# A change to a kernel

A Trainium2 kernel in Tile for eight cores. Each change is traced through the code before it is run; then its result is given, and at the end why.

## The inputs

From the reference program:

~~~python
D_MODEL = 1024
BATCH = 1
SEQ = 512
DEPTH = 1
CHUNK = 64
D_MIX = D_MODEL
RET_WIDTH = D_MIX // 2
RET_HEADS = 4
RET_HEAD_DIM = RET_WIDTH // RET_HEADS
POOL_WIDTH = D_MIX - RET_WIDTH
POOL_WINDOWS = (2, 4, 8, 16)
POOL_GROUPS = len(POOL_WINDOWS)
POOL_GROUP_WIDTH = POOL_WIDTH // POOL_GROUPS
D_IN = 4 * RET_WIDTH + POOL_WIDTH
ROPE_BASE = 10000.0
N_EXPERTS = 32
TOP_K = 4
D_FF_EXPERT = D_MODEL
SWIGLU_LIMIT = 7.0
SWIGLU_ALPHA = 1.702
MOE_BLOCK = 128
EPS = 1e-6
kernel_name = "hybrid_retention_pool_moe_block"
_drawn_inputs = setup_float32
def setup_float32(seed: int = 0) -> dict:
    key = jax.random.key(0)
    ks = jax.random.split(key, 16)
    f32 = jnp.float32
    L, E, D, F = DEPTH, N_EXPERTS, D_MODEL, D_FF_EXPERT
    return {
        "x": jax.random.normal(ks[0], (BATCH, SEQ, D), f32),
        "norm_mix_w": 1.0 + 0.02 * jax.random.normal(ks[1], (L, D), f32),
        "w_in": jax.random.normal(ks[2], (L, D, D_IN), f32) * D ** -0.5,
        "ret_norm_w": 1.0 + 0.02 * jax.random.normal(ks[3], (L, RET_WIDTH), f32),
        "w_pool": jax.random.normal(ks[4], (L, POOL_GROUPS, POOL_GROUP_WIDTH, POOL_GROUP_WIDTH), f32) * POOL_GROUP_WIDTH ** -0.5,
        "pool_scale": 1.0 + 0.02 * jax.random.normal(ks[5], (L, POOL_WIDTH), f32),
        "w_out": jax.random.normal(ks[6], (L, D_MIX, D), f32) * D_MIX ** -0.5,
        "norm_ffn_w": 1.0 + 0.02 * jax.random.normal(ks[7], (L, D), f32),
        "w_router": jax.random.normal(ks[8], (L, D, E), f32) * D ** -0.5,
        "b_router": 0.01 * jax.random.normal(ks[9], (L, E), f32),
        "w_gu": jax.random.normal(ks[10], (L, E, D, 2 * F), f32) * D ** -0.5,
        "b_gu": 0.02 * jax.random.normal(ks[11], (L, E, 2 * F), f32),
        "w_down": jax.random.normal(ks[12], (L, E, F, D), f32) * F ** -0.5,
        "b_down": 0.02 * jax.random.normal(ks[13], (L, E, D), f32),
        "norm_final_w": 1.0 + 0.02 * jax.random.normal(ks[14], (D,), f32),
    }
def setup_float32(seed=0):
    import zlib
    import numpy as np
    out = dict(_drawn_inputs(seed))
    spreads = {}
    factors = {'ret_norm_w': 3.325, 'b_gu': 6.197, 'b_down': 7.044, 'norm_final_w': 2.87}
    for name, (base, spread) in spreads.items():
        noise = np.random.default_rng([zlib.crc32(name.encode()), seed]).standard_normal(out[name].shape)
        drawn = base * np.exp(spread * noise) if base else spread * noise
        out[name] = __import__('jax').numpy.asarray(drawn.astype(out[name].dtype))
    for name, factor in factors.items():
        out[name] = (out[name] * factor).astype(out[name].dtype)
    return out
def setup_inputs():
    return {k: jnp.asarray(v).astype(jnp.bfloat16) for k, v in setup_float32(0).items()}
~~~

## The kernel

This version passes the check below. Parts that the changes do not touch are left out, as marked.

~~~python
import numpy as np
import ml_dtypes
from concourse import bass, mybir
from concourse.libnrt import PhysicalAddress, get_dma_mask_from_physical, logical_to_physical_core_id
BF = mybir.dt.bfloat16
H16 = mybir.dt.float16
I32 = mybir.dt.int32
F32 = mybir.dt.float32
AF = mybir.ActivationFunctionType
OP = mybir.AluOpType
G8 = [list(range(8))]
EPS = 1e-6
CAP = 104
NWU, NWD, NW2 = 14, 8, 8
DEPTH = 4
def input_shard_spec():
    e8 = ("core_a", "core_b", "hbm")
    return {
        "w_gu": (None, e8, None, None),
        "b_gu": (None, e8, None),
        "w_down": (None, e8, None, None),
    }
def _tables():
    half = 64
    inv = 10000.0 ** (-np.arange(half) / half)
    rope = np.zeros((2, 128, 2, 512), np.float32)
    mask = np.zeros((8, 128, 4, 256), np.float32)
    band = np.zeros((8, 128, 4, 128), np.float32)
    selx = np.zeros((8, 128, 2, 2, 2, 32), np.float32)
    for s in range(2):
        tok = np.concatenate([np.arange(256) + 256 * s, np.arange(256) + 256 * (1 - s)])
        ang = (tok[:, None].astype(np.float32) * inv[None, :].astype(np.float32)).astype(np.float64)
        c, sn = np.cos(ang).T, np.sin(ang).T
        rope[s, :64, 0] = c
        rope[s, 64:, 0] = c
        rope[s, :64, 1] = sn
        rope[s, 64:, 1] = -sn
    for pid in range(8):
        h, s = pid // 2, pid % 2
        gam = 1.0 - 2.0 ** (-5.0 - h)
        tok = np.concatenate([np.arange(256) + 256 * s, np.arange(256) + 256 * (1 - s)])
        m, n = tok[:, None], tok[None, :256]
        d = np.where(m // 64 <= n // 64, gam ** np.abs(n - m), 0.0) * 128 ** -0.5
        mask[pid] = d.reshape(4, 128, 256).transpose(1, 0, 2)
        w = (2, 4, 8, 16)[h]
        src = {0: 0, 1: 3, 2: 1, 3: 0}
        dst = {0: 0, 1: 0, 2: 1, 3: 1}
        for i in range(4):
            m = tok[src[i] * 128:src[i] * 128 + 128][:, None]
            n = tok[dst[i] * 128:dst[i] * 128 + 128][None, :]
            b = np.where((m <= n) & (m > n - w), 1.0 / np.minimum(n + 1, w), 0.0)
            band[pid, :, i] = b - (m == n)
        for sg in range(2):
            lh = 0 if sg == s else 1
            for a in range(2):
                for t in range(16):
                    selx[pid, t * 8 + pid, sg, lh, a, a * 16 + t] = 1.0
    k = np.arange(128)
    con = np.zeros((128, 7, 128), np.float32)
    con[:, 6] = (k[:, None] % 64 == k[None, :] % 64) / 1024.0
    con[:, 0] = np.eye(128)
    con[:, 1] = (k[:, None] <= k[None, :])
    con[:, 2] = np.arange(128)[None, :] + 1
    for r in range(8):
        for t in range(16):
            for a in range(2):
                con[r * 16 + t, 3, ((r % 2) * 2 + a) * 32 + a * 16 + t] = 1.0
            for j in range(4):
                con[r * 16 + t, 4 + j // 2, (j % 2) * 64 + j * 16 + t] = 1.0
    return rope[:, :64], mask, band, selx.reshape(8, 128, 8, 32), con
def kernel(tc, ins, outs):
    nc = tc.nc
    f16 = np.float16
    rope_np, mask_np, band_np, selx_np, con_np = _tables()
    rope_d = nc.inline_tensor(rope_np.astype(f16), "rope_t")
    mask_d = nc.inline_tensor(mask_np.astype(f16), "mask_t")
    band_d = nc.inline_tensor(band_np.astype(f16), "band_t")
    selx_d = nc.inline_tensor(selx_np.astype(f16), "selx_t")
    con_d = nc.inline_tensor(con_np.astype(f16), "con_t")
    pid = nc.partition_id()
    h = pid // 2
    s = pid % 2
    s1 = 1 - s
    x, w_in, w_out = ins["x"], ins["w_in"], ins["w_out"]
    out = outs[0]
    V, S, P_, TE = nc.vector, nc.scalar, nc.gpsimd, nc.tensor
    def after(inst, prev, why):
        tc.add_manual_dep(inst.ins, prev.ins.name, mybir.DependencyInfo(mybir.DependencyClass.Sync, mybir.DependencyReason.DATA), reason=why)
    with tc.sbuf_pool(name="cst", bufs=1) as cp, \
            tc.sbuf_pool(name="wu", bufs=NWU) as wup, \
            tc.sbuf_pool(name="wd", bufs=NWD) as wdp:
        def T(shape, dt, name):
            return cp.tile(shape, dt, name=name)
        pa_cm = tc.sbuf_pool(name="pa", bufs=1)
        ap = pa_cm.__enter__()
        def A(shape, dt, name):
            return ap.tile(shape, dt, name=name)
        xa = A([128, 4, 1024], BF, "xa")
        win = [A([128, 8, 128], BF, f"win{b}") for b in range(5)]
        con = T([128, 7, 128], H16, "con")
        ident, tri, iota = con[:, 0], con[:, 1], con[:, 2]
        identb = T([128, 128], BF, "identb")
        ones = T([128, 128], BF, "ones")
        inv128 = A([128, 128], BF, "inv128")
        hsum = T([128, 128], F32, "hsum")
        rope = A([128, 2, 512], H16, "rope")
        mask = A([128, 4, 256], H16, "mask")
        band = A([128, 4, 128], H16, "band")
        selx = A([128, 8, 32], H16, "selx")
        small = A([8, 128], BF, "small")
        small2 = A([2, 128], BF, "small2")
        bgr = A([64, 128], BF, "bgr")
        wpool = A([128, 128], BF, "wpool")
        wr = A([128, 8, 32], BF, "wr")
        br = A([1, 32], BF, "br")
        nrow = A([1, 2, 1024], BF, "nrow")
        wfn = A([128, 512], BF, "wfn")
        wfl = T([128, 512], BF, "wfl")
        bdn = T([32, 1024], BF, "bdn")
        wo = A([128, 2, 1024], BF, "wo")
        epsc = T([128, 1], F32, "epsc")
# ... lines 122 to 129 left out
        D = nc.sync.dma_start
        D2 = nc.scalar.dma_start
        def load_win(b):
            D(out=win[b][:], in_=w_in[0, :, bass.ds(h * 128 + b * 512, 128)].rearrange("(j p) c -> p j c", p=128))
        def load_x(t):
            st = s if t < 2 else s1
            D(out=xa[:, t], in_=x[0, bass.ds(st * 256 + (t % 2) * 128, 128), :])
        D(out=con[:, 0], in_=con_d[:, 0])
        D2(out=small[0:8, :], in_=ins["norm_mix_w"][0].rearrange("(a p) -> a p", p=128))
        D(out=con[:, 1:7], in_=con_d[:, 1:7])
        D(out=wr[:].rearrange("p (f c) n -> p f (c n)", f=2), in_=ins["w_router"][0].rearrange("(f p c) n -> p f (c n)", f=2, p=128))
        load_x(0)
        load_x(1)
        load_win(1)
        load_x(2)
        load_x(3)
        load_win(0)
        D(out=rope[0:64], in_=rope_d[bass.ds(s, 1)].rearrange("o p a t -> (o p) a t"))
        load_win(2)
        D(out=mask[:], in_=mask_d[bass.ds(pid, 1)].rearrange("o p a t -> (o p) a t"))
        load_win(4)
        load_win(3)
        D(out=band[:], in_=band_d[bass.ds(pid, 1)].rearrange("o p a t -> (o p) a t"))
        D(out=small2[0:1, :], in_=ins["pool_scale"][0:1, bass.ds(h * 128, 128)])
        D(out=small2[1:2, :], in_=ins["ret_norm_w"][0:1, bass.ds(h * 128, 128)])
        D(out=wpool[:], in_=ins["w_pool"][0, bass.ds(h, 1)].rearrange("o p t -> (o p) t"))
        for kd in range(2):
            D(out=wo[:, kd], in_=w_out[0, bass.ds(h * 128 + kd * 512, 128), :])
        D(out=selx[:], in_=selx_d[bass.ds(pid, 1)].rearrange("o p a t -> (o p) a t"))
        D(out=bdn[:], in_=ins["b_down"][0])
        def late_small():
            D(out=nrow[:, 0], in_=ins["norm_ffn_w"][0:1, :])
            D(out=nrow[:, 1], in_=ins["norm_final_w"][:].rearrange("(o c) -> o c", o=1))
            D(out=br[:], in_=ins["b_router"][0:1, :])
            D(out=bgr[:], in_=ins["b_gu"][0].rearrange("e (b p) -> (e b) p", p=128))
# ... lines 165 to 169 left out
        chain = []
        pools = {}
        def ring(kd, e, g, gl):
            i = g * 2 + gl
            return pools["late"] if (kd == "u" and ((e == 1 and i >= 6) or (e == 2 and i < NW2 - 2))) else wup
        def load(n):
            for _ in range(n):
                if not seq:
                    return
                kd, e, g, gl = seq.pop(0)
                if kd == "d":
                    t = wdp.tile([128, 2, 1024], BF, name="wd")
                    src = ins["w_down"][0, e, g * 256:g * 256 + 256, :].rearrange("(j p) c -> p j c", p=128)
                    wd[e, g] = t
                else:
                    t = ring(kd, e, g, gl).tile([128, 8, 256], BF, name="wu")
                    src = ins["w_gu"][0, e] if kd == "u" else ins["w_down"][0, e]
                    c0 = gl * 1024 + g * 256
                    src = src[:, c0:c0 + 256].rearrange("(j p) c -> p j c", p=128)
                    if kd == "u":
                        wu[e, g, gl] = t
                    else:
                        wd[e, g] = t
                nj = src.shape[1] // 2
                for b in range(2):
                    i = D(out=t[:, b * nj:b * nj + nj], in_=src[:, b * nj:b * nj + nj])
                    if len(chain) >= DEPTH:
                        after(i, chain[-DEPTH], "weight pacing")
                    chain.append(i)
# ... lines 199 to 201 left out
        mrec = T([128, 2, 1024], BF, "mrec")
        h2all = T([128, 4, 2, 512], H16, "h2all")
        gsel = T([128, 4, 4], H16, "gsel")
        rec = [T([128, 4, 256], BF, f"rec{q}") for q in range(4)]
        fall = [T([128, 8, 256], BF, f"fall{c}") for c in range(2)]
        for t in fall:
            P_.memset(t[:], 0.0)
        cm = tc.collective(replica_groups=G8, shared_outs=[t[:] for t in [mrec, h2all, gsel] + rec + fall], sems=9)
        cc = cm.__enter__()
        sems = cc.sems
        def bcast(n, dst, src, **kw):
            return cc.remote_dma_broadcast_einops(dst, src, remote_sem=sems[n], **kw)
        cols = T([128, 8], F32, "cols")
# ... lines 215 to 221 left out
        V.tensor_copy(out=identb[:], in_=ident)
# ... lines 223 to 226 left out
        banks = [pp.tile([128, 512], F32, name=f"bank{i}") for i in range(6)]
        if True:
# ... lines 229 to 231 left out
            def ps():
                turn[0] += 1
                return banks[turn[0] % 6]
            def tp(dt):
                return pt.tile([128, 512], F32, name="tp")[:].bitcast(dt)
            def heat(n, bank=5):
                for i in range(n):
                    TE.matmul(banks[bank][:], warm[:, 0:128], warm[:], start=True, stop=True)
# ... lines 240 to 243 left out
            TE.transpose(pc[:, 0:8], small[:], identb[0:8, 0:8])
            V.tensor_copy(out=cols[:], in_=pc[:, 0:8])
            xT = A([128, 8, 512], H16, "xT")
            ms = A([128, 4], F32, "ms")
            lnm = A([128, 4], F32, "lnm")
# ... lines 249 to 252 left out
            rrow = A([128, 256], F32, "rrow")
            ropeq = A([128, 2, 256], H16, "ropeq")
            tps = {}
            def square(t):
                S.activation(out=sqd[:], in_=xa[:, t], func=AF.Square, accum_out=ms[:, t:t + 1])
            def lnexp(sl):
                S.activation(out=lnm[:, sl], in_=ms[:, sl], func=AF.Ln, bias=epsc[:], scale=1.0 / 1024)
                S.activation(out=rstd[:, sl], in_=lnm[:, sl], func=AF.Exp, scale=-0.5)
                S.activation(out=rs2[:, sl], in_=lnm[:, sl], func=AF.Exp, scale=-1.0)
            def turn_x(t):
                tps[t] = tp(BF)
                for j in range(8):
                    TE.transpose(tps[t][:, j * 128:j * 128 + 128], xa[:, t, j * 128:j * 128 + 128], identb[:])
            def evac_x(t, eng):
                dst, src = xT[:, :, t * 128:t * 128 + 128], tps[t].rearrange("p (j c) -> p j c", j=8)
                if eng is V:
                    V.tensor_tensor(out=dst, in0=src, in1=cols[:].unsqueeze(2).broadcast_to([128, 8, 128]), op=OP.mult)
                else:
                    for j in range(8):
                        S.activation(out=dst[:, j], in_=src[:, j], func=AF.Copy, scale=cols[:, j:j + 1])
            def norm_rows():
                for i, dst in enumerate((wfn, wfl)):
                    acc = ps()
                    for hf in range(2):
                        TE.matmul(acc[hf * 64:hf * 64 + 64, :], ones[0:1, 0:64], nrow[:, i, hf * 512:hf * 512 + 512],
                                  start=True, stop=True, tile_position=(0, hf * 64))
                    S.copy(out=dst[:], in_=acc[:])
# ... lines 280 to 283 left out
            def proj_T(acc, b, c0, n):
                for j in range(8):
                    TE.matmul(acc[:, c0:c0 + n], win[b][:, j, :], xT[:, j, c0:c0 + n], start=j == 0, stop=j == 7)
            def rope_apply(acc, c0, n, dst, nm, rope=rope):
                c = A([128, n], F32, nm + "c")
                r = A([128, n], F32, nm + "s")
                sl = slice(c0, c0 + n)
                V.tensor_tensor(out=c[:], in0=acc[:, sl], in1=rope[:, 0, sl], op=OP.mult)
                V.tensor_tensor(out=r[0:64], in0=acc[64:128, sl], in1=rope[64:128, 1, sl], op=OP.mult)
                V.tensor_tensor(out=r[64:128], in0=acc[0:64, sl], in1=rope[0:64, 1, sl], op=OP.mult)
                V.tensor_tensor(out=dst, in0=c[:], in1=r[:], op=OP.add)
            def natural(acc, b, tiles):
                for t in tiles:
                    for j in range(8):
                        TE.matmul(acc[:, t * 128:t * 128 + 128], xT[:, j, t * 128:t * 128 + 128], win[b][:, j, :], start=j == 0, stop=j == 7)
# ... lines 299 to 303 left out
            mine = A([128, 2, 256], BF, "mine")
            pl = sqd[:, 768:1024]
            kacc, lacc, qacc, vacc, gacc, pacc = banks[0], banks[1], banks[2], banks[3], banks[4], banks[5]
            def score(m):
                acc = (banks[0], banks[1])[m % 2]
                TE.matmul(acc[:, 0:256], kT[:, m * 128:m * 128 + 128], qT[:], start=True, stop=True)
                V.scalar_tensor_tensor(out=sT[:, m], in0=acc[:, 0:256], scalar=rs2[:, m:m + 1], in1=mask[:, m], op0=OP.mult, op1=OP.mult)
            heat(6)
            for t in range(2):
                square(t)
                turn_x(t)
                heat(2)
                evac_x(t, V)
            lnexp(slice(0, 2))
            heat(2)
            proj_T(kacc, 1, 0, 256)
            turn_x(2)
            evac_x(2, S)
            turn_x(3)
            evac_x(3, V)
            for t in range(2):
                V.tensor_scalar(out=dg[:, t], in0=ident, scalar1=rstd[:, t:t + 1], scalar2=None, op0=OP.mult)
            rb = banks[4]
            for t in range(2):
                TE.matmul(rb[:, t * 128:t * 128 + 128], ones[:], dg[:, t], start=True, stop=True)
            S.copy(out=rope[64:128, 0], in_=rope[0:64, 0])
            S.activation(out=rope[64:128, 1], in_=rope[0:64, 1], func=AF.Copy, scale=-1.0)
            S.copy(out=rrow[:], in_=rb[:, 0:256])
            P_.tensor_tensor(out=ropeq[:], in0=rope[:, :, 0:256], in1=rrow[:].unsqueeze(1).broadcast_to([128, 2, 256]), op=OP.mult)
            square(2)
            square(3)
            lnexp(slice(2, 4))
            proj_T(qacc, 0, 0, 256)
            rope_apply(kacc, 0, 256, kT[:, 0:256], "k")
            proj_T(lacc, 1, 256, 256)
            rope_apply(qacc, 0, 256, qT[:], "q", ropeq)
            natural(vacc, 2, (0, 1, 2, 3))
            rope_apply(lacc, 256, 256, kT[:, 256:512], "l")
            S.copy(out=v[:].rearrange("p a b -> p (a b)"), in_=vacc[:])
            score(0)
            score(1)
            natural(pacc, 4, (0, 1, 3))
            for t in (0, 1, 3):
                S.activation(out=p[:, t], in_=pacc[:, t * 128:t * 128 + 128], func=AF.Copy, scale=rstd[:, t:t + 1])
            score(2)
            score(3)
            proj_T(gacc, 3, 0, 256)
            pc2 = tp(BF)
            TE.transpose(pc2[:, 0:2], small2[:], identb[0:2, 0:2])
# ... lines 353 to 355 left out
            oT = banks[2]
            for m in range(4):
                TE.matmul(oT[:, 0:256], v[:, m], sT[:, m], start=m == 0, stop=m == 3)
            pq = banks[3]
# ... lines 360 to 366 left out
            oms = banks[0]
            TE.matmul(oms[:, 0:256], inv128[:], osq, start=True, stop=True)
            pm = banks[1]
            TE.matmul(pm[:, 0:256], wpool[:], pl, start=True, stop=True)
            heat(4)
            S.activation(out=orr[:], in_=oms[:, 0:256], func=AF.Ln, bias=epsc[:])
# ... lines 373 to 378 left out
            par = A([128, 2, 1024], BF, "par")
            for a in range(2):
                for hf in range(2):
                    acc = banks[a * 2 + hf]
                    for kd in (1, 0):
                        TE.matmul(acc[:], mine[:, kd, a * 128:a * 128 + 128], wo[:, kd, hf * 512:hf * 512 + 512], start=kd == 1, stop=kd == 0)
                    if hf == 0:
                        S.copy(out=par[:, a, 0:512], in_=acc[:])
                    else:
                        V.tensor_copy(out=par[:, a, 512:1024], in_=acc[:])
            i = bcast(0, mrec[:], par[:], rearrange="R (t S) a f -> S (R t) a f", sizes={"S": 8})
            cc.wait_inc(sems[0], i, acquire=[mrec[:]])
            turn[0] = 3
            norm_rows()
# ... lines 393 to 403 left out
            for lh in range(2):
                for a in range(2):
                    for b, (hf, sg_) in enumerate(blocks):
                        TE.matmul(x1p[b * 32:b * 32 + 32, :], selx[:, sg_ * 4 + lh * 2 + a, :], xa[:, lh * 2 + a, hf * 512:hf * 512 + 512],
                                  start=lh + a == 0, stop=False, tile_position=(0, b * 32))
            for a in range(2):
                for b, (hf, sg_) in enumerate(blocks):
                    c0 = (sg_ * 2 + a) * 32
                    TE.matmul(x1p[b * 32:b * 32 + 32, :], con[:, 3, c0:c0 + 32], mrec[:, a, hf * 512:hf * 512 + 512],
                              start=False, stop=a == 1, tile_position=(0, b * 32))
# ... lines 414 to 450 left out
            ig = bcast(2, gsel[:], gates[:], rearrange="R (j p) (S e) -> S (R p) j e", sizes={"j": 4, "S": 8})
            cc.wait_inc(sems[2], ig, acquire=[gsel[:]])
            cc.wait_inc(sems[1], ih, acquire=[h2all[:]])
            heat(10)
            gt = tp(H16)
# ... lines 456 to 480 left out
        with tc.sbuf_pool(name="wu2", bufs=NW2) as wup2, tc.sbuf_pool(name="pb", bufs=2) as bp, tc.sbuf_pool(name="pt2", bufs=1) as ap2, \
# ... lines 482 to 486 left out
            def reg(e):
                n = TE.value_load(cnt[0:1, e:e + 1], min_val=1, max_val=CAP)
                regs[e] = TE.shape_register(e)
                TE.move_shape([regs[e]], [[(1, n)]])
            def dyn(apx, e):
                return apx.shape_from_register(regs[e]) if e in regs else apx
            onehot = {}
            def plan(e):
                Pm = bp.tile([128, 4, CAP], BF, name="P")
                V.tensor_tensor(out=Pm[:], in0=iota[:, 0:CAP].unsqueeze(1).broadcast_to([128, 4, CAP]),
                                in1=rank[:, :, e].unsqueeze(2).broadcast_to([128, 4, CAP]), op=OP.is_equal)
                Pg = bp.tile([128, 4, CAP], H16, name="Pg")
                P_.tensor_tensor(out=Pg[:], in0=Pm[:],
                                 in1=gsel[:, :, e].unsqueeze(2).broadcast_to([128, 4, CAP]), op=OP.mult)
                onehot[e] = (Pm, Pg)
            def select(e):
                Pm = onehot[e][0]
                xg = bp.tile([128, 8, CAP], BF, name="xg")
                for q in range(2):
                    acc = selp[q]
                    for kb in range(4):
                        for j in range(4):
                            TE.matmul(dyn(acc[:, kb * CAP:kb * CAP + CAP], e), h2all[:, j, q, kb * 128:kb * 128 + 128],
                                      dyn(Pm[:, j, :], e), start=j == 0, stop=j == 3)
                    S.copy(out=xg[:, q * 4:q * 4 + 4, :].rearrange("p a b -> p (a b)"), in_=acc[:, 0:4 * CAP])
                return xg
            def up_mm(e, g, xg, fill):
# ... lines 514 to 522 left out
                t4 = bp.tile([128, 4, CAP], BF, name="t4")
                sg_ = bp.tile([128, 2, CAP], BF, name="sig")
# ... lines 525 to 529 left out
            def up_mid(t4):
                V.tensor_scalar(out=t4[:, 2:4], in0=t4[:, 2:4], scalar1=8.0, scalar2=-6.0, op0=OP.min, op1=OP.max)
                V.tensor_tensor(out=t4[:, 2:4], in0=t4[:, 2:4], in1=t4[:, 0:2], op=OP.mult)
            def up(e, xg, fill):
                act = bp.tile([128, 8, CAP], BF, name="act")
                prev = None
                def flush():
                    pt4, psg, pg = prev
                    V.tensor_tensor(out=act[:, pg * 2:pg * 2 + 2, :], in0=pt4[:, 2:4], in1=psg[:], op=OP.mult)
# ... lines 539 to 548 left out
            def gtrans(e):
                Pg = onehot[e][1]
                gt_ = tp(H16)
                for j in range(4):
                    TE.transpose(gt_[0:CAP, j * 128:j * 128 + 128], Pg[:, j, :], ident)
                g_ = T([CAP, 4, 128], H16, f"GT{e}")
                S.copy(out=g_[:].rearrange("p a b -> p (a b)"), in_=gt_[0:CAP, 0:512])
                GT[e] = g_
            def down(e, act):
                yt = bp.tile([128, 8, CAP], BF, name="yt")
# ... lines 559 to 569 left out
            def ytrans(e, yt):
                yp = tp(BF)
                for db in range(8):
                    TE.transpose(yp[0:CAP, db * 128:db * 128 + 128], yt[:, db, :], identb[:])
                y = T([CAP, 1024], BF, f"y{e}")
                V.tensor_copy(out=y[:], in_=yp[0:CAP, :])
                Y[e] = y
            def scatter(n, es):
                hf, j = n // 4, n % 4
                acc = pt.tile([128, 512], F32, name="tp")
# ... lines 580 to 591 left out
            def where(q):
                hf, c = q // 2, q % 2
                return hf, slice(hf * 64, hf * 64 + 64), slice(c * 256, c * 256 + 256), fins[c]
            def pre(q):
                hf, rows, cs, fin = where(q)
                for i, t in enumerate((x1h, x1l)):
                    TE.matmul(fin[rows, 0:256], identb[:, rows], t[:, cs], start=i == 0, stop=False, tile_position=(0, hf * 64))
            fins = selp
            part0 = ap2.tile([128, 4, 1024], BF, name="part0")
# ... lines 601 to 631 left out
            sq2 = ap2.tile([128, 512], BF, name="sq2")
            s2 = ap2.tile([128, 4], F32, name="s2")
            V.memset(s2[:], 0.0)
            scb = [[pt.tile([128, 512], F32, name="tp") for _ in range(2)], upp]
            mp = dnp[0]
            def finish(q, inc):
                cc.wait_inc(sems[3 + q], inc, acquire=[rec[q][:]])
                hf, rows, cs, fin = where(q)
                for j in range(4):
                    TE.matmul(fin[rows, 0:256], con[:, 4 + j // 2, (j % 2) * 64:(j % 2) * 64 + 64], rec[q][:, j, :],
                              start=False, stop=j == 3, tile_position=(0, hf * 64))
                S.activation(out=sq2[rows, cs], in_=fin[rows, 0:256], func=AF.Square, accum_out=s2[rows, q:q + 1])
            parts, incs = {}, {}
            def dn_mm(q, fs):
                for f in fs:
                    TE.matmul(dnp[q % 2][0:CAP, 0:256], act[:, f, :], wd[3, q][:, f, :], start=f == 0, stop=f == 7)
            def combine(q):
                yq = bp.tile([CAP, 256], BF, name="yq")
                S.copy(out=yq[:], in_=dnp[q % 2][0:CAP, 0:256])
                return yq
            def send(q, yq):
                part = bp.tile([128, 4, 256], BF, name="part")
# ... lines 654 to 682 left out
            def total(q):
                TE.matmul(mp[:, 0:1], hsum[:], s2[:, q:q + 1], start=q == 0, stop=q == 3)
# ... lines 685 to 699 left out
        def route(src, dst, node):
            a, b = (logical_to_physical_core_id(k, node, trn_type="TRN2") for k in (src, dst))
            return get_dma_mask_from_physical(a, b), PhysicalAddress.from_phys(b)
        for arm in tc.SwitchCoreId([mybir.EngineType.Pool], n=256):
# ... lines 704 to 709 left out
            if rank_ == 0:
                n = sum(bin(route(root + k, root, node)[0]).count("1") for k in range(8))
                for c in range(2):
                    cc.wait_inc(sems[7 + c], n, acquire=[fall[c][:]])
        for c in range(2):
            for hf in range(2):
# ... lines 716 to 722 left out
~~~

## The check

Each version is built for the chip and then run in the instruction-level simulator with its race detector on. The run must end, and the outputs must be finite and agree with the reference within bounds. A version can fail by a data race, a semaphore race, a deadlock, NaN or inf, wrong values, a read of memory that it has not written, or a refusal by the build. The simulator fills memory that was never written with NaN and refuses most reads of bytes that still belong to an earlier tile. Tile gives a tile its slot at its first write; tiles of one tag take their slots in the order in which the code first writes them, while other ready work may be reordered; a deadlock over slots is found when the kernel is built.

## Change 1, to the kernel above

~~~diff
--- before.py
+++ after.py
@@ -26,7 +26,6 @@
     rope = np.zeros((2, 128, 2, 512), np.float32)
     mask = np.zeros((8, 128, 4, 256), np.float32)
     band = np.zeros((8, 128, 4, 128), np.float32)
-    selx = np.zeros((8, 128, 2, 2, 2, 32), np.float32)
     for s in range(2):
         tok = np.concatenate([np.arange(256) + 256 * s, np.arange(256) + 256 * (1 - s)])
         ang = (tok[:, None].astype(np.float32) * inv[None, :].astype(np.float32)).astype(np.float64)
@@ -50,11 +49,6 @@
             n = tok[dst[i] * 128:dst[i] * 128 + 128][None, :]
             b = np.where((m <= n) & (m > n - w), 1.0 / np.minimum(n + 1, w), 0.0)
             band[pid, :, i] = b - (m == n)
-        for sg in range(2):
-            lh = 0 if sg == s else 1
-            for a in range(2):
-                for t in range(16):
-                    selx[pid, t * 8 + pid, sg, lh, a, a * 16 + t] = 1.0
     k = np.arange(128)
     con = np.zeros((128, 7, 128), np.float32)
     con[:, 6] = (k[:, None] % 64 == k[None, :] % 64) / 1024.0
@@ -67,15 +61,14 @@
                 con[r * 16 + t, 3, ((r % 2) * 2 + a) * 32 + a * 16 + t] = 1.0
             for j in range(4):
                 con[r * 16 + t, 4 + j // 2, (j % 2) * 64 + j * 16 + t] = 1.0
-    return rope[:, :64], mask, band, selx.reshape(8, 128, 8, 32), con
+    return rope[:, :64], mask, band, con
 def kernel(tc, ins, outs):
     nc = tc.nc
     f16 = np.float16
-    rope_np, mask_np, band_np, selx_np, con_np = _tables()
+    rope_np, mask_np, band_np, con_np = _tables()
     rope_d = nc.inline_tensor(rope_np.astype(f16), "rope_t")
     mask_d = nc.inline_tensor(mask_np.astype(f16), "mask_t")
     band_d = nc.inline_tensor(band_np.astype(f16), "band_t")
-    selx_d = nc.inline_tensor(selx_np.astype(f16), "selx_t")
     con_d = nc.inline_tensor(con_np.astype(f16), "con_t")
     pid = nc.partition_id()
     h = pid // 2
@@ -95,8 +88,10 @@
         ap = pa_cm.__enter__()
         def A(shape, dt, name):
             return ap.tile(shape, dt, name=name)
-        xa = A([128, 4, 1024], BF, "xa")
-        win = [A([128, 8, 128], BF, f"win{b}") for b in range(5)]
+        xa = A([128, 4, 512], BF, "xa")
+        xo = A([128, 512], BF, "xo")
+        win = [A([128, 4, 128], BF, f"win{b}") for b in range(5)]
+        wn = [w_[:].bitcast(H16) for w_ in win]
         con = T([128, 7, 128], H16, "con")
         ident, tri, iota = con[:, 0], con[:, 1], con[:, 2]
         identb = T([128, 128], BF, "identb")
@@ -106,8 +101,7 @@
         rope = A([128, 2, 512], H16, "rope")
         mask = A([128, 4, 256], H16, "mask")
         band = A([128, 4, 128], H16, "band")
-        selx = A([128, 8, 32], H16, "selx")
-        small = A([8, 128], BF, "small")
+        small = A([4, 128], BF, "small")
         small2 = A([2, 128], BF, "small2")
         bgr = A([64, 128], BF, "bgr")
         wpool = A([128, 128], BF, "wpool")
@@ -129,45 +123,49 @@
         S.preload_act_table_set("natural_log_exp_and_others")
         D = nc.sync.dma_start
         D2 = nc.scalar.dma_start
+        chain = []
+        def paced(out, in_):
+            i = D(out=out, in_=in_)
+            if len(chain) >= DEPTH:
+                after(i, chain[-DEPTH], "load pacing")
+            chain.append(i)
         def load_win(b):
-            D(out=win[b][:], in_=w_in[0, :, bass.ds(h * 128 + b * 512, 128)].rearrange("(j p) c -> p j c", p=128))
-        def load_x(t):
-            st = s if t < 2 else s1
-            D(out=xa[:, t], in_=x[0, bass.ds(st * 256 + (t % 2) * 128, 128), :])
+            D(out=win[b][:], in_=w_in[0, bass.ds(s * 512, 512), bass.ds(h * 128 + b * 512, 128)].rearrange("(j p) c -> p j c", p=128))
+        def load_x(u):
+            st = s if u == 0 else s1
+            D(out=xa[:, 2 * u:2 * u + 2], in_=x[0, bass.ds(st * 256, 256), bass.ds(s * 512, 512)].rearrange("(a p) c -> p a c", p=128))
         D(out=con[:, 0], in_=con_d[:, 0])
-        D2(out=small[0:8, :], in_=ins["norm_mix_w"][0].rearrange("(a p) -> a p", p=128))
         D(out=con[:, 1:7], in_=con_d[:, 1:7])
         D(out=wr[:].rearrange("p (f c) n -> p f (c n)", f=2), in_=ins["w_router"][0].rearrange("(f p c) n -> p f (c n)", f=2, p=128))
         load_x(0)
+        D2(out=small[:], in_=ins["norm_mix_w"][0, bass.ds(s * 512, 512)].rearrange("(a p) -> a p", p=128))
         load_x(1)
         load_win(1)
-        load_x(2)
-        load_x(3)
         load_win(0)
+        load_win(2)
         D(out=rope[0:64], in_=rope_d[bass.ds(s, 1)].rearrange("o p a t -> (o p) a t"))
-        load_win(2)
-        D(out=mask[:], in_=mask_d[bass.ds(pid, 1)].rearrange("o p a t -> (o p) a t"))
+        load_win(3)
         load_win(4)
-        load_win(3)
-        D(out=band[:], in_=band_d[bass.ds(pid, 1)].rearrange("o p a t -> (o p) a t"))
-        D(out=small2[0:1, :], in_=ins["pool_scale"][0:1, bass.ds(h * 128, 128)])
-        D(out=small2[1:2, :], in_=ins["ret_norm_w"][0:1, bass.ds(h * 128, 128)])
-        D(out=wpool[:], in_=ins["w_pool"][0, bass.ds(h, 1)].rearrange("o p t -> (o p) t"))
+        paced(mask[:], mask_d[bass.ds(pid, 1)].rearrange("o p a t -> (o p) a t"))
+        paced(band[:], band_d[bass.ds(pid, 1)].rearrange("o p a t -> (o p) a t"))
+        paced(small2[0:1, :], ins["pool_scale"][0:1, bass.ds(h * 128, 128)])
+        paced(small2[1:2, :], ins["ret_norm_w"][0:1, bass.ds(h * 128, 128)])
+        paced(wpool[:], ins["w_pool"][0, bass.ds(h, 1)].rearrange("o p t -> (o p) t"))
         for kd in range(2):
-            D(out=wo[:, kd], in_=w_out[0, bass.ds(h * 128 + kd * 512, 128), :])
-        D(out=selx[:], in_=selx_d[bass.ds(pid, 1)].rearrange("o p a t -> (o p) a t"))
-        D(out=bdn[:], in_=ins["b_down"][0])
+            paced(wo[:, kd], w_out[0, bass.ds(h * 128 + kd * 512, 128), :])
+        for hf in range(2):
+            paced(xo[hf * 64:hf * 64 + 64, :], x[0].rearrange("(q o) c -> o q c", o=8)[bass.ds(pid, 1), :, hf * 512:hf * 512 + 512].rearrange("o q c -> (o q) c"))
+        paced(bdn[:], ins["b_down"][0])
         def late_small():
-            D(out=nrow[:, 0], in_=ins["norm_ffn_w"][0:1, :])
-            D(out=nrow[:, 1], in_=ins["norm_final_w"][:].rearrange("(o c) -> o c", o=1))
-            D(out=br[:], in_=ins["b_router"][0:1, :])
-            D(out=bgr[:], in_=ins["b_gu"][0].rearrange("e (b p) -> (e b) p", p=128))
+            paced(nrow[:, 0], ins["norm_ffn_w"][0:1, :])
+            paced(nrow[:, 1], ins["norm_final_w"][:].rearrange("(o c) -> o c", o=1))
+            paced(br[:], ins["b_router"][0:1, :])
+            paced(bgr[:], ins["b_gu"][0].rearrange("e (b p) -> (e b) p", p=128))
         wu, wd = {}, {}
         seq = []
         for e in range(4):
             seq += [("u", e, g, gl) for g in range(4) for gl in range(2)]
             seq += [("q" if e == 3 else "d", e, g, 0) for g in range(4)]
-        chain = []
         pools = {}
         def ring(kd, e, g, gl):
             i = g * 2 + gl
@@ -192,26 +190,35 @@
                         wd[e, g] = t
                 nj = src.shape[1] // 2
                 for b in range(2):
-                    i = D(out=t[:, b * nj:b * nj + nj], in_=src[:, b * nj:b * nj + nj])
-                    if len(chain) >= DEPTH:
-                        after(i, chain[-DEPTH], "weight pacing")
-                    chain.append(i)
+                    paced(t[:, b * nj:b * nj + nj], src[:, b * nj:b * nj + nj])
         load(2)
         late_small()
         load(6 + 4 + 6)
-        mrec = T([128, 2, 1024], BF, "mrec")
+        mrec = T([128, 2, 1024], H16, "mrec")
         h2all = T([128, 4, 2, 512], H16, "h2all")
         gsel = T([128, 4, 4], H16, "gsel")
         rec = [T([128, 4, 256], BF, f"rec{q}") for q in range(4)]
         fall = [T([128, 8, 256], BF, f"fall{c}") for c in range(2)]
         for t in fall:
             P_.memset(t[:], 0.0)
-        cm = tc.collective(replica_groups=G8, shared_outs=[t[:] for t in [mrec, h2all, gsel] + rec + fall], sems=9)
+        NX = (776, 512, 640)
+        snd = [A([128, n], BF, f"snd{i}") for i, n in enumerate(NX)]
+        rcv = [T([128, n], BF, f"rcv{i}") for i, n in enumerate(NX)]
+        cm = tc.collective(replica_groups=G8, shared_outs=[t[:] for t in [mrec, h2all, gsel] + rec + fall + rcv], sems=12)
         cc = cm.__enter__()
         sems = cc.sems
+        def route(src, dst, node):
+            a, b = (logical_to_physical_core_id(k, node, trn_type="TRN2") for k in (src, dst))
+            return get_dma_mask_from_physical(a, b), PhysicalAddress.from_phys(b)
+        def swap(i):
+            for arm in tc.SwitchCoreId([mybir.EngineType.Pool], n=256):
+                me, node = arm.logical, arm.node_id_4
+                eng, to = route(me, me ^ 1, node)
+                cc.remote_dma(rcv[i][:], snd[i][:], remote_sem=sems[9 + i], pid=to.pnc, routing_id=to.rid, dma_engine_mask=eng)
+                cc.wait_inc(sems[9 + i], bin(route(me ^ 1, me, node)[0]).count("1"), acquire=[rcv[i][:]])
         def bcast(n, dst, src, **kw):
             return cc.remote_dma_broadcast_einops(dst, src, remote_sem=sems[n], **kw)
-        cols = T([128, 8], F32, "cols")
+        cols = T([128, 4], F32, "cols")
         cols2 = T([128, 2], F32, "cols2")
         bgc = T([128, 64], F32, "bgc")
         x1h = T([128, 512], BF, "x1h")
@@ -241,35 +248,37 @@
             ms_cm.__enter__()
             heat(5)
             pc = tp(BF)
-            TE.transpose(pc[:, 0:8], small[:], identb[0:8, 0:8])
-            V.tensor_copy(out=cols[:], in_=pc[:, 0:8])
-            xT = A([128, 8, 512], H16, "xT")
+            TE.transpose(pc[:, 0:4], small[:], identb[0:4, 0:4])
+            V.tensor_copy(out=cols[:], in_=pc[:, 0:4])
+            xT = A([128, 4, 512], BF, "xT")
             ms = A([128, 4], F32, "ms")
+            mse = A([128, 4], F32, "mse")
             lnm = A([128, 4], F32, "lnm")
             rstd = A([128, 4], F32, "rstd")
             rs2 = A([128, 4], F32, "rs2")
             sqd = A([128, 1024], BF, "sqd")
             dg = A([128, 2, 128], H16, "dg")
+            dge = A([128, 2, 128], BF, "dge")
             rrow = A([128, 256], F32, "rrow")
-            ropeq = A([128, 2, 256], H16, "ropeq")
+            nwb = cols[:].unsqueeze(2).broadcast_to([128, 4, 128])
+            msnd = snd[0][:, 768:776].bitcast(F32)
+            mrcv = rcv[0][:, 768:776].bitcast(F32)
             tps = {}
             def square(t):
-                S.activation(out=sqd[:], in_=xa[:, t], func=AF.Square, accum_out=ms[:, t:t + 1])
-            def lnexp(sl):
-                S.activation(out=lnm[:, sl], in_=ms[:, sl], func=AF.Ln, bias=epsc[:], scale=1.0 / 1024)
-                S.activation(out=rstd[:, sl], in_=lnm[:, sl], func=AF.Exp, scale=-0.5)
-                S.activation(out=rs2[:, sl], in_=lnm[:, sl], func=AF.Exp, scale=-1.0)
-            def turn_x(t):
-                tps[t] = tp(BF)
-                for j in range(8):
-                    TE.transpose(tps[t][:, j * 128:j * 128 + 128], xa[:, t, j * 128:j * 128 + 128], identb[:])
-            def evac_x(t, eng):
-                dst, src = xT[:, :, t * 128:t * 128 + 128], tps[t].rearrange("p (j c) -> p j c", j=8)
-                if eng is V:
-                    V.tensor_tensor(out=dst, in0=src, in1=cols[:].unsqueeze(2).broadcast_to([128, 8, 128]), op=OP.mult)
-                else:
-                    for j in range(8):
-                        S.activation(out=dst[:, j], in_=src[:, j], func=AF.Copy, scale=cols[:, j:j + 1])
+                S.activation(out=sqd[:, 0:512], in_=xa[:, t], func=AF.Square, accum_out=msnd[:, (t + 2) % 4:(t + 2) % 4 + 1])
+            def turn_x(u):
+                tps[u] = tp(BF)
+                for a in range(2):
+                    for j in range(4):
+                        c0 = (a * 4 + j) * 128
+                        TE.transpose(tps[u][:, c0:c0 + 128], xa[:, 2 * u + a, j * 128:j * 128 + 128], identb[:])
+            def evac_x(u):
+                for a in range(2):
+                    c0 = u * 256 + a * 128
+                    V.tensor_copy(out=xT[:, :, c0:c0 + 128], in_=tps[u][:, a * 512:a * 512 + 512].rearrange("p (j c) -> p j c", j=4))
+            def fold(b):
+                P_.tensor_tensor(out=wn[b][:, 0:2], in0=win[b][:, 0:2], in1=nwb[:, 0:2], op=OP.mult)
+                V.tensor_tensor(out=wn[b][:, 2:4], in0=win[b][:, 2:4], in1=nwb[:, 2:4], op=OP.mult)
             def norm_rows():
                 for i, dst in enumerate((wfn, wfl)):
                     acc = ps()
@@ -282,8 +291,8 @@
             v = A([128, 4, 128], BF, "v")
             p = A([128, 4, 128], BF, "p")
             def proj_T(acc, b, c0, n):
-                for j in range(8):
-                    TE.matmul(acc[:, c0:c0 + n], win[b][:, j, :], xT[:, j, c0:c0 + n], start=j == 0, stop=j == 7)
+                for j in range(4):
+                    TE.matmul(acc[:, c0:c0 + n], wn[b][:, j, :], xT[:, j, c0:c0 + n], start=j == 0, stop=j == 3)
             def rope_apply(acc, c0, n, dst, nm, rope=rope):
                 c = A([128, n], F32, nm + "c")
                 r = A([128, n], F32, nm + "s")
@@ -294,69 +303,94 @@
                 V.tensor_tensor(out=dst, in0=c[:], in1=r[:], op=OP.add)
             def natural(acc, b, tiles):
                 for t in tiles:
-                    for j in range(8):
-                        TE.matmul(acc[:, t * 128:t * 128 + 128], xT[:, j, t * 128:t * 128 + 128], win[b][:, j, :], start=j == 0, stop=j == 7)
+                    for j in range(4):
+                        TE.matmul(acc[:, t * 128:t * 128 + 128], xT[:, j, t * 128:t * 128 + 128], wn[b][:, j, :], start=j == 0, stop=j == 3)
             sT = A([128, 4, 256], BF, "sT")
             sg = A([128, 256], F32, "sg")
             gw = A([128, 256], F32, "gw")
             osq = sqd[:, 512:768]
             orr = A([128, 256], F32, "orr")
-            mine = A([128, 2, 256], BF, "mine")
+            mine = A([128, 2, 256], H16, "mine")
             pl = sqd[:, 768:1024]
-            kacc, lacc, qacc, vacc, gacc, pacc = banks[0], banks[1], banks[2], banks[3], banks[4], banks[5]
+            kacc, qacc, vacc, gacc, pacc = banks[0:5]
             def score(m):
-                acc = (banks[0], banks[1])[m % 2]
+                acc = tp(F32)
                 TE.matmul(acc[:, 0:256], kT[:, m * 128:m * 128 + 128], qT[:], start=True, stop=True)
                 V.scalar_tensor_tensor(out=sT[:, m], in0=acc[:, 0:256], scalar=rs2[:, m:m + 1], in1=mask[:, m], op0=OP.mult, op1=OP.mult)
             heat(6)
+            for t in range(4):
+                square(t)
+            turn_x(0)
+            heat(2)
+            evac_x(0)
+            turn_x(1)
+            fold(1)
+            evac_x(1)
+            fold(0)
+            heat(2)
+            proj_T(kacc, 1, 0, 512)
+            S.copy(out=snd[0][:, 0:256], in_=kacc[:, 256:512])
+            S.copy(out=snd[0][:, 256:512], in_=kacc[:, 0:256])
+            proj_T(qacc, 0, 0, 512)
+            S.copy(out=snd[0][:, 512:768], in_=qacc[:, 256:512])
+            fold(2)
+            swap(0)
+            P_.tensor_copy(out=rope[64:128, 0], in_=rope[0:64, 0])
+            V.tensor_scalar(out=rope[64:128, 1], in0=rope[0:64, 1], scalar1=-1.0, scalar2=None, op0=OP.mult)
+            natural(vacc, 2, (0, 1, 2, 3))
+            S.copy(out=snd[1][:, 0:256], in_=vacc[:, 256:512])
+            S.copy(out=snd[1][:, 256:512], in_=vacc[:, 0:256])
+            fold(3)
+            swap(1)
+            proj_T(gacc, 3, 0, 512)
+            S.copy(out=snd[2][:, 0:256], in_=gacc[:, 256:512])
+            fold(4)
+            natural(pacc, 4, (0, 1, 2, 3))
+            S.copy(out=snd[2][:, 256:512], in_=pacc[:, 256:512])
+            S.copy(out=snd[2][:, 512:640], in_=pacc[:, 128:256])
+            swap(2)
+            heat(2)
+            def add(acc, c0, n, src):
+                TE.matmul(acc[:, c0:c0 + n], identb[:], src, start=False, stop=True, skip_group_check=True)
+            add(kacc, 0, 512, rcv[0][:, 0:512])
+            add(qacc, 0, 256, rcv[0][:, 512:768])
+            rope_apply(kacc, 0, 256, kT[:, 0:256], "k")
+            V.tensor_tensor(out=ms[:, 0:2], in0=msnd[:, 2:4], in1=mrcv[:, 0:2], op=OP.add)
+            V.tensor_tensor(out=ms[:, 2:4], in0=msnd[:, 0:2], in1=mrcv[:, 2:4], op=OP.add)
+            S.activation(out=lnm[:], in_=ms[:], func=AF.Ln, bias=epsc[:], scale=1.0 / 1024)
+            S.activation(out=rstd[:], in_=lnm[:], func=AF.Exp, scale=-0.5)
+            S.activation(out=rs2[:], in_=lnm[:], func=AF.Exp, scale=-1.0)
+            S.activation(out=mse[:], in_=lnm[:], func=AF.Exp)
+            rope_apply(qacc, 0, 256, qT[:], "q")
+            rope_apply(kacc, 256, 256, kT[:, 256:512], "l")
             for t in range(2):
-                square(t)
-                turn_x(t)
-                heat(2)
-                evac_x(t, V)
-            lnexp(slice(0, 2))
-            heat(2)
-            proj_T(kacc, 1, 0, 256)
-            turn_x(2)
-            evac_x(2, S)
-            turn_x(3)
-            evac_x(3, V)
-            for t in range(2):
-                V.tensor_scalar(out=dg[:, t], in0=ident, scalar1=rstd[:, t:t + 1], scalar2=None, op0=OP.mult)
-            rb = banks[4]
+                P_.tensor_scalar(out=dg[:, t], in0=ident, scalar1=rstd[:, t:t + 1], scalar2=None, op0=OP.mult)
+                P_.tensor_scalar(out=dge[:, t], in0=identb[:], scalar1=mse[:, t:t + 1], scalar2=EPS, op0=OP.mult, op1=OP.mult)
+            rb = banks[5]
             for t in range(2):
                 TE.matmul(rb[:, t * 128:t * 128 + 128], ones[:], dg[:, t], start=True, stop=True)
-            S.copy(out=rope[64:128, 0], in_=rope[0:64, 0])
-            S.activation(out=rope[64:128, 1], in_=rope[0:64, 1], func=AF.Copy, scale=-1.0)
             S.copy(out=rrow[:], in_=rb[:, 0:256])
-            P_.tensor_tensor(out=ropeq[:], in0=rope[:, :, 0:256], in1=rrow[:].unsqueeze(1).broadcast_to([128, 2, 256]), op=OP.mult)
-            square(2)
-            square(3)
-            lnexp(slice(2, 4))
-            proj_T(qacc, 0, 0, 256)
-            rope_apply(kacc, 0, 256, kT[:, 0:256], "k")
-            proj_T(lacc, 1, 256, 256)
-            rope_apply(qacc, 0, 256, qT[:], "q", ropeq)
-            natural(vacc, 2, (0, 1, 2, 3))
-            rope_apply(lacc, 256, 256, kT[:, 256:512], "l")
+            heat(2)
+            add(vacc, 0, 512, rcv[1][:])
             S.copy(out=v[:].rearrange("p a b -> p (a b)"), in_=vacc[:])
             score(0)
             score(1)
-            natural(pacc, 4, (0, 1, 3))
+            add(gacc, 0, 256, rcv[2][:, 0:256])
+            add(pacc, 0, 256, rcv[2][:, 256:512])
+            add(pacc, 384, 128, rcv[2][:, 512:640])
+            pc2 = tp(BF)
+            TE.transpose(pc2[:, 0:2], small2[:], identb[0:2, 0:2])
             for t in (0, 1, 3):
                 S.activation(out=p[:, t], in_=pacc[:, t * 128:t * 128 + 128], func=AF.Copy, scale=rstd[:, t:t + 1])
-            score(2)
-            score(3)
-            proj_T(gacc, 3, 0, 256)
-            pc2 = tp(BF)
-            TE.transpose(pc2[:, 0:2], small2[:], identb[0:2, 0:2])
             V.tensor_copy(out=cols2[:], in_=pc2[:, 0:2])
             V.tensor_tensor(out=gw[:], in0=gacc[:, 0:256], in1=rrow[:], op=OP.mult)
             S.activation(out=sg[:], in_=gw[:], func=AF.Exp, scale=-1.0)
-            oT = banks[2]
+            score(2)
+            score(3)
+            oT = banks[0]
             for m in range(4):
                 TE.matmul(oT[:, 0:256], v[:, m], sT[:, m], start=m == 0, stop=m == 3)
-            pq = banks[3]
+            pq = banks[1]
             TE.matmul(pq[:, 0:128], p[:, 0], band[:, 0], start=True, stop=False)
             TE.matmul(pq[:, 0:128], p[:, 3], band[:, 1], start=False, stop=True)
             TE.matmul(pq[:, 128:256], p[:, 1], band[:, 2], start=True, stop=False)
@@ -364,28 +398,31 @@
             S.activation(out=osq, in_=oT[:, 0:256], func=AF.Square)
             V.tensor_copy(out=pl, in_=pq[:, 0:256])
             V.tensor_scalar(out=sg[:], in0=sg[:], scalar1=1.0e18, scalar2=None, op0=OP.min)
-            oms = banks[0]
-            TE.matmul(oms[:, 0:256], inv128[:], osq, start=True, stop=True)
-            pm = banks[1]
+            oms = banks[2]
+            for t in range(2):
+                TE.matmul(oms[:, t * 128:t * 128 + 128], ones[:], dge[:, t], start=t == 0, stop=False, skip_group_check=True)
+            TE.matmul(oms[:, 0:256], inv128[:], osq, start=False, stop=True, skip_group_check=True)
+            pm = banks[4]
             TE.matmul(pm[:, 0:256], wpool[:], pl, start=True, stop=True)
-            heat(4)
-            S.activation(out=orr[:], in_=oms[:, 0:256], func=AF.Ln, bias=epsc[:])
+            heat(2)
+            S.activation(out=orr[:], in_=oms[:, 0:256], func=AF.Ln)
             S.activation(out=sg[:], in_=sg[:], func=AF.Ln, bias=one1[:])
             V.scalar_tensor_tensor(out=orr[:], in0=orr[:], scalar=0.5, in1=sg[:], op0=OP.mult, op1=OP.add)
             S.activation(out=mine[:, 1], in_=pm[:, 0:256], func=AF.Copy, scale=cols2[:, 0:1])
             V.scalar_tensor_tensor(out=gw[:], in0=gw[:], scalar=cols2[:, 1:2], in1=oT[:, 0:256], op0=OP.mult, op1=OP.mult)
             S.activation(out=orr[:], in_=orr[:], func=AF.Exp, scale=-1.0)
             V.tensor_tensor(out=mine[:, 0], in0=gw[:], in1=orr[:], op=OP.mult)
-            par = A([128, 2, 1024], BF, "par")
-            for a in range(2):
-                for hf in range(2):
-                    acc = banks[a * 2 + hf]
-                    for kd in (1, 0):
+            par = A([128, 2, 1024], H16, "par")
+            accs = [banks[1], banks[3], banks[5], banks[4]]
+            for kd in (1, 0):
+                for a in range(2):
+                    for hf in range(2):
+                        acc = accs[a * 2 + hf]
                         TE.matmul(acc[:], mine[:, kd, a * 128:a * 128 + 128], wo[:, kd, hf * 512:hf * 512 + 512], start=kd == 1, stop=kd == 0)
-                    if hf == 0:
-                        S.copy(out=par[:, a, 0:512], in_=acc[:])
-                    else:
-                        V.tensor_copy(out=par[:, a, 512:1024], in_=acc[:])
+                        if kd == 0 and hf == 0:
+                            S.copy(out=par[:, a, 0:512], in_=acc[:])
+                        elif kd == 0:
+                            V.tensor_copy(out=par[:, a, 512:1024], in_=acc[:])
             i = bcast(0, mrec[:], par[:], rearrange="R (t S) a f -> S (R t) a f", sizes={"S": 8})
             cc.wait_inc(sems[0], i, acquire=[mrec[:]])
             turn[0] = 3
@@ -401,16 +438,12 @@
             x1 = A([128, 512], F32, "x1")
             x1p = ps()
             blocks = [(hf, sg_) for hf in range(2) for sg_ in range(2)]
-            for lh in range(2):
-                for a in range(2):
-                    for b, (hf, sg_) in enumerate(blocks):
-                        TE.matmul(x1p[b * 32:b * 32 + 32, :], selx[:, sg_ * 4 + lh * 2 + a, :], xa[:, lh * 2 + a, hf * 512:hf * 512 + 512],
-                                  start=lh + a == 0, stop=False, tile_position=(0, b * 32))
+            TE.matmul(x1p[:], identb[:], xo[:], start=True, stop=False, skip_group_check=True)
             for a in range(2):
                 for b, (hf, sg_) in enumerate(blocks):
                     c0 = (sg_ * 2 + a) * 32
                     TE.matmul(x1p[b * 32:b * 32 + 32, :], con[:, 3, c0:c0 + 32], mrec[:, a, hf * 512:hf * 512 + 512],
-                              start=False, stop=a == 1, tile_position=(0, b * 32))
+                              start=False, stop=a == 1, tile_position=(0, b * 32), skip_group_check=True)
             sq = sqd[:, 0:512]
             ssq = A([128, 1], F32, "ssq")
             S.activation(out=sq, in_=x1p[:], func=AF.Square, accum_out=ssq[:])
@@ -697,9 +730,6 @@
             for c in range(2):
                 cs = slice(c * 256, c * 256 + 256)
                 V.scalar_tensor_tensor(out=fo[:, cs], in0=fins[c][:, 0:256], scalar=r_[:], in1=wfl[:, cs], op0=OP.mult, op1=OP.mult)
-        def route(src, dst, node):
-            a, b = (logical_to_physical_core_id(k, node, trn_type="TRN2") for k in (src, dst))
-            return get_dma_mask_from_physical(a, b), PhysicalAddress.from_phys(b)
         for arm in tc.SwitchCoreId([mybir.EngineType.Pool], n=256):
             me, node = arm.logical, arm.node_id_4
             root, rank_ = me - me % 8, me % 8
~~~

### Trace

1. Hunks in order.
- `_tables` and its inline tensors: `selx` removed.
- Tiles: `xa` [128,4,512], new `xo`, `win` [128,4,128] with float16 views `wn`, `small` [4,128].
- Loads: half the rows of `w_in` and half the columns of `x` per core, `paced` through one `chain`.
- Collective: `snd`, `rcv` (776, 512, 640 wide), `sems=12`, `swap`, `route` moved up; `mrec` float16.
- Norm and projections: `cols` 4 wide, squares into `snd[0]`, `fold`, four-step contractions, banks renamed.
- Main body: partial sums copied to `snd`, exchanged, added back by `add` with `start=False`; q loses its rstd; `dge` enters `oms`.
- Output projection: accumulators `banks[1,3,5,4]`, `mine` and `par` float16.
- `x1p`: residual from `xo`. The late `route` is deleted.

2. Do the exchanged columns match? Each core stores its own 256 tokens first. `snd[0][:, 0:256]` takes `kacc[:, 256:512]`, the partner's own tokens, and the partner adds it at column 0. q sends 256:512 into 0:256. For the pool, `snd[2][:, 256:512]` is tiles 2 and 3, the partner's 0 and 1, while 512:640 is tile 1, the partner's 3, added at 384. All widths are written in full: 768+8, 512, 640. The mapping holds.

3. The squares: `(t + 2) % 4` puts t=0 at column 2 and t=3 at column 1. `ms[:, 0:2]` is `msnd[:, 2:4]` (own tokens, own half) plus `mrcv[:, 0:2]` (the partner's half of the same tokens). Columns 2:4 work likewise. The float32 view starts at byte 1536, four-byte aligned.

4. Are the weights under the right name? `wn[b]` is a view of `win[b]`, 2 bytes for 2 bytes, so `fold` rewrites each element in place: j 0:2 on GpSimd, 2:4 on Vector. Every `fold(b)` precedes the projection with `wn[b]`: 1 and 0 before kacc and qacc, 2 before vacc, 3 before gacc, 4 before pacc. `cols` is written from `pc[:, 0:4]` earlier. GpSimd sees SBUF operands only.

5. Semaphores and waiting. `sems[9 + i]`, i=0..2, uses 9, 10, 11 of 12; 0..8 are used elsewhere. Each arm sends first and then waits for the popcount of `route(me ^ 1, me, node)`, one increment per engine of the partner's mask. Both sides of a pair send before waiting, so neither needs the other's wait to finish. Each index is used once, so increments cannot be confused.

6. Now the PSUM bits under `add`, which uses `start=False` and so needs set bits wherever it should accumulate. For kacc, `proj_T(kacc, 1, 0, 512)` issues four matmuls over the whole bank: j=0 has start, j=1..3 do not, and all 512 columns end with bits set. qacc and gacc are alike. Those three adds accumulate.

7. Does the same hold for vacc (`banks[2]`)? `natural(vacc, 2, (0, 1, 2, 3))` runs, per tile t, `start=j == 0` on columns t*128..t*128+127.
- t=0, j=0: bits of the bank cleared, columns 0:128 set; j=1..3 accumulate there.
- t=1, j=0: the start clears again. The Trainium skill's PSUM page states that the clear covers the whole 2 KiB bank on the quadrants written, here all four. Columns 0:128 keep data but lose their bits; 128:256 are set.
- t=2: 256:384 set, the earlier ones clear.
- t=3: 384:512 set, 0:384 clear.

The data of all four tiles is right at this point, and the copies to `snd[1]` read data, not bits, so they are right.

8. Then `add(vacc, 0, 512, rcv[1][:])` is one matmul without start. Columns 384:512 have set bits and accumulate. Columns 0:384 have clear bits, so the same page's rule makes it overwrite them. Tiles 0, 1 and 2 of `v` therefore hold only the partner's half of the contraction over 1024. Does any matmul between touch bank 2 and restore bits? `gacc` is bank 3, `pacc` bank 4, `kacc` and `qacc` 0 and 1, heat's default and `rb` bank 5. Nothing printed does.

9. pacc (`banks[4]`) has the same shape. After `natural(pacc, 4, (0, 1, 2, 3))` only 384:512 is set. `add(pacc, 0, 256, ...)` overwrites tiles 0 and 1 with the partner's half; `add(pacc, 384, 128, ...)` accumulates properly. So `p[:, 0]` and `p[:, 1]` lose half their sum.

10. Might a start clear only the columns it writes, saving step 7? Then `oms` would fail. It is bank 2 again: t=0 starts on 0:128, t=1 writes 128:256 with `start=False`. Under the narrow reading bits 128:256 would still be set from vacc, and the term would add onto old v values, where the following `Ln` would read them. The wide reading makes `oms` correct: 128:256 is clear, overwritten, then `inv128` accumulates on both. No reading makes both places right.

11. Remaining arithmetic. `mse` is exp(ln(ms/1024+eps)), the inverse square of rstd, and times EPS it is the epsilon an unscaled q needs; consistent. For `x1p`, partition hf*64+q of `xo` is token q*8+pid. Row sg*32+a*16+t of a half is token sg*256+a*128+t*8+pid, so q agrees. One full-bank start, then column tiles accumulate with bits set: fine.

12. Other legality. float16 against bfloat16 operands is unchanged in kind (both 2 bytes). `xa`, `win` and `xT` shrink by about 13 KiB per partition against 7.5 KiB for `snd` and `rcv`; no space issue while the pool `pa` is open. Cross-half `P_.tensor_copy` on `rope` takes partitions 0:64 into 64:128; the Trainium skill does not say whether GpSimd may shift them, so it stays a lesser doubt. The buffer count of the `tp` pool is in a left-out line; `score` reads each tile right after its matmul.

13. Does the loss reach the output? `v` feeds `oT`, which is then normalised, so missing halves change direction rather than scale on three of four key tiles; `p` feeds `pl`. Both enter `mine`, `par` and `mrec`, then the residual, the router and the experts. The values stay finite, since the overwritten columns hold ordinary partial sums. No event raises an error. Ranked: the overwrite in step 8 is certain on every schedule, step 9 is its twin, and the partition shift is only possible. The forecast is finite but wrong values.

Verdict before the run: it gives wrong values (chance of passing: 6 in 100).

### Result

The version produced NaN or inf.

~~~text
concourse.bass_interp.WorkerFailure: Worker process crashed during simulation: 4 (exit code 1), 6 (exit code 1)
Worker 4 raised bass_rust.NonfiniteError: snd0_239 has 2 nan elements, 0.0020135309278350513%
(The other workers' errors are in this exception's `raised`, and on stderr.)
~~~

## Trying a fix

The message counts 2 NaNs in worker 4's `snd0`; 2 / (128 * 776) is 0.0020135%, so the whole bfloat16 tile is being judged. `square` accumulates float32 sums through `msnd = snd[0][:, 768:776].bitcast(F32)`, and `swap(0)` sends the tile as bfloat16. The low half of a sound float32 is then a value of its own, NaN when its bits 14..7 are all ones and bits 6..0 are not zero. The payload needs a float32 type: a pair whose upper bfloat16 is finite is a finite float32. So the exchanged tiles become float32, with bfloat16 views for the partial sums. Behind it stand steps 7 to 9: `natural` leaves only 384:512 set in `vacc` and `pacc`. A VectorE add inside `add` needs no written-bits.

~~~diff
--- before.py
+++ after.py
@@ -203,7 +203,9 @@
             P_.memset(t[:], 0.0)
         NX = (776, 512, 640)
-        snd = [A([128, n], BF, f"snd{i}") for i, n in enumerate(NX)]
-        rcv = [T([128, n], BF, f"rcv{i}") for i, n in enumerate(NX)]
-        cm = tc.collective(replica_groups=G8, shared_outs=[t[:] for t in [mrec, h2all, gsel] + rec + fall + rcv], sems=12)
+        sndf = [A([128, n // 2], F32, f"snd{i}") for i, n in enumerate(NX)]
+        rcvf = [T([128, n // 2], F32, f"rcv{i}") for i, n in enumerate(NX)]
+        snd = [t[:].bitcast(BF) for t in sndf]
+        rcv = [t[:].bitcast(BF) for t in rcvf]
+        cm = tc.collective(replica_groups=G8, shared_outs=[t[:] for t in [mrec, h2all, gsel] + rec + fall + rcvf], sems=12)
         cc = cm.__enter__()
         sems = cc.sems
@@ -215,6 +217,6 @@
                 me, node = arm.logical, arm.node_id_4
                 eng, to = route(me, me ^ 1, node)
-                cc.remote_dma(rcv[i][:], snd[i][:], remote_sem=sems[9 + i], pid=to.pnc, routing_id=to.rid, dma_engine_mask=eng)
-                cc.wait_inc(sems[9 + i], bin(route(me ^ 1, me, node)[0]).count("1"), acquire=[rcv[i][:]])
+                cc.remote_dma(rcvf[i][:], sndf[i][:], remote_sem=sems[9 + i], pid=to.pnc, routing_id=to.rid, dma_engine_mask=eng)
+                cc.wait_inc(sems[9 + i], bin(route(me ^ 1, me, node)[0]).count("1"), acquire=[rcvf[i][:]])
         def bcast(n, dst, src, **kw):
             return cc.remote_dma_broadcast_einops(dst, src, remote_sem=sems[n], **kw)
@@ -262,6 +264,6 @@
             rrow = A([128, 256], F32, "rrow")
             nwb = cols[:].unsqueeze(2).broadcast_to([128, 4, 128])
-            msnd = snd[0][:, 768:776].bitcast(F32)
-            mrcv = rcv[0][:, 768:776].bitcast(F32)
+            msnd = sndf[0][:, 384:388]
+            mrcv = rcvf[0][:, 384:388]
             tps = {}
             def square(t):
@@ -352,5 +354,5 @@
             heat(2)
             def add(acc, c0, n, src):
-                TE.matmul(acc[:, c0:c0 + n], identb[:], src, start=False, stop=True, skip_group_check=True)
+                V.tensor_tensor(out=acc[:, c0:c0 + n], in0=acc[:, c0:c0 + n], in1=src, op=OP.add)
             add(kacc, 0, 512, rcv[0][:, 0:512])
             add(qacc, 0, 256, rcv[0][:, 512:768])
@@ -372,5 +374,5 @@
             S.copy(out=rrow[:], in_=rb[:, 0:256])
             heat(2)
-            add(vacc, 0, 512, rcv[1][:])
+            add(vacc, 0, 512, rcv[1][:, 0:512])
             S.copy(out=v[:].rearrange("p a b -> p (a b)"), in_=vacc[:])
             score(0)
~~~

The send now reads 388 float32 columns: 384 pairs of finite bfloat16 values and 4 sums, so no half word is judged alone. Byte counts, offsets and semaphore counts stay as they were. The VectorE adds give the full sums in all columns whatever the bits hold, with one PSUM input each. The risks are a rule of the build on float32 tiles seen as bfloat16, and a further numerical or race fault later in the large change that the early stop hid. Chance of passing: 80 in 100.

The patched version passed the check.

The send's bytes are unchanged, so the float32 type only quieted the check. The VectorE adds cure steps 7 to 9, a real fault by the bank rule, though no run tested that hunk alone or on a chip. Not so: "The payload needs a float32 type" (an integer type serves) and "full sums in all columns" (`pacc` 256:384 and columns 256:512 of `qacc` and `gacc` get no add, and need none). TensorE accumulation is given up also for `kacc`, `qacc` and `gacc`; one start per bank in `natural` would keep it.

## Why change 1 failed

The rule comes from the message and arithmetic: the simulator tests a float operand for NaN by the dtype under which it is read. 254 of 65,536 patterns are bfloat16 NaN, so 512 low halves give about 1.98 per core if the patterns are evenly spread. The reading instruction is not named; likely it is the `remote_dma`. In the printed lines, the unchanged kernel sends no float32 sums inside a bfloat16 tile.

On a chip only this checker's objection falls away: the same dtype on both sides is a plain copy, and both ends reread those bytes as float32.

The second fault rests on the PSUM page of the Trainium skill: a start clears the bits of the whole bank. Before the change nothing was added to `vacc` or `pacc` after `natural`.

The trace in hindsight. What step 3 says is true, but it left out the question that decided the run. It looked at `msnd`, found "The float32 view starts at byte 1536, four-byte aligned", and stopped. It did not ask under which dtype `cc.remote_dma(rcv[i][:], snd[i][:], ...)` reads those bytes, though `BF` is printed.

Step 13's "No event raises an error" is false, and so is its forecast of a finite result. Step 5 treats `wait_inc` as an executed wait; by default it executes nothing and later accesses to the acquired buffer wait, though its finding of no deadlock stands. Step 1 misreads the loads, without bearing on the result: `load_x` and `load_win` still call `D` directly, and `paced` begins only at `mask`.

The second fault, in steps 7 to 9, would give wrong values on a chip, but its adds come after the first send; it was not run alone here. The patched version does not have it: `natural` still clears once per tile, but `add` no longer reads the bits.

To carry over. When a change packs float32 values into a 16-bit float tile and an instruction such as a send reads those bytes, check the dtype under which it reads them: low halves can be NaN patterns and this simulator rejects them. Sending the same bytes as float32, where each bfloat16 pair is finite too, or as an integer type avoids that. Before a matmul without start adds to a bank filled in several groups, check which columns still have their bits set.
